# A change to a kernel

A Trainium2 kernel in raw Bass. Each change is traced through the code before it is run; then its result is given, and at the end why.

## The inputs

From the reference program:

~~~python
D_MODEL = 1024
BATCH = 1
SEQ = 1024
DEPTH = 1
DEC_BATCH = 8
DEC_SEQ = 4
PAST_LEN = 8192
PAGE_SIZE = 128
D_CONV = D_MODEL // 2
D_POOL = D_MODEL - D_CONV
D_MIX = D_CONV + D_POOL
CONV_WIDTH = 31
CONV_CTX = CONV_WIDTH - 1
CONV_HEADS = 8
POOL_WINDOWS = (2, 4, 8, 16)
N_POOL_GROUPS = len(POOL_WINDOWS)
POOL_GROUP = D_POOL // N_POOL_GROUPS
POOL_CTX = max(POOL_WINDOWS) - 1
N_MEM = 256
X_HEADS = 4
X_HEAD_DIM = D_MODEL // X_HEADS
D_FF = 4 * D_MODEL
LN_EPS = 1e-5
DN_ALPHA = (2.0 * DEPTH) ** 0.25
DN_BETA = (8.0 * DEPTH) ** -0.25
kernel_name = "hybrid_conv_pool_xattn_decoder_step"
_drawn_inputs = setup_inputs
def setup_inputs(seed: int = 0) -> dict:
    key = jax.random.key(seed)
    ks = iter(jax.random.split(key, 40))
    nrm = lambda shape, scale: jax.random.normal(next(ks), shape, jnp.float32) * scale
    d_in = 2 * D_CONV + D_POOL
    return {
        "x_prompt": nrm((BATCH, SEQ, D_MODEL), 1.0),
        "x_sample": nrm((DEC_BATCH, DEC_SEQ, D_MODEL), 1.0),
        "mem_prompt": nrm((BATCH, N_MEM, D_MODEL), 1.0),
        "cache_mem_k": nrm((DEPTH, DEC_BATCH, N_MEM, X_HEADS, X_HEAD_DIM), 1.0),
        "cache_mem_v": nrm((DEPTH, DEC_BATCH, N_MEM, X_HEADS, X_HEAD_DIM), DN_BETA),
        "state_conv": nrm((DEPTH, DEC_BATCH, CONV_CTX, D_CONV), 0.5),
        "state_pool": nrm((DEPTH, DEC_BATCH, POOL_CTX, D_POOL), 1.0),
        "w_in": nrm((DEPTH, D_MODEL, d_in), D_MODEL ** -0.5),
        "b_in": nrm((DEPTH, d_in), 0.02),
        "conv_w": nrm((DEPTH, CONV_WIDTH, D_CONV), CONV_WIDTH ** -0.5),
        "conv_b": nrm((DEPTH, D_CONV), 0.02),
        "gn_g": 1.0 + nrm((DEPTH, D_CONV), 0.02),
        "gn_b": nrm((DEPTH, D_CONV), 0.02),
        "pool_w": nrm((DEPTH, N_POOL_GROUPS, POOL_GROUP, POOL_GROUP), POOL_GROUP ** -0.5),
        "pool_scale": 1.0 + nrm((DEPTH, D_POOL), 0.1),
        "w_out": nrm((DEPTH, D_MIX, D_MODEL), D_MIX ** -0.5 * DN_BETA),
        "ln1_g": 1.0 + nrm((DEPTH, D_MODEL), 0.02),
        "ln1_b": nrm((DEPTH, D_MODEL), 0.02),
        "xq_w": nrm((DEPTH, D_MODEL, D_MODEL), D_MODEL ** -0.5),
        "xk_w": nrm((DEPTH, D_MODEL, D_MODEL), D_MODEL ** -0.5),
        "xv_w": nrm((DEPTH, D_MODEL, D_MODEL), D_MODEL ** -0.5 * DN_BETA),
        "xo_w": nrm((DEPTH, D_MODEL, D_MODEL), D_MODEL ** -0.5 * DN_BETA),
        "ln2_g": 1.0 + nrm((DEPTH, D_MODEL), 0.02),
        "ln2_b": nrm((DEPTH, D_MODEL), 0.02),
        "w1": nrm((DEPTH, D_MODEL, D_FF), D_MODEL ** -0.5),
        "b1": nrm((DEPTH, D_FF), 0.02),
        "w2": nrm((DEPTH, D_FF, D_MODEL), D_FF ** -0.5 * DN_BETA),
        "b2": nrm((DEPTH, D_MODEL), 0.02),
        "ln3_g": 1.0 + nrm((DEPTH, D_MODEL), 0.02),
        "ln3_b": nrm((DEPTH, D_MODEL), 0.02),
    }
def setup_inputs(seed=0):
    import zlib
    import numpy as np
    out = dict(_drawn_inputs(seed))
    spreads = {}
    factors = {'b_in': 2.689,
     'conv_b': 6.293,
     'gn_g': 21.4,
     'gn_b': 22.128,
     'ln1_g': 2.729,
     'ln1_b': 2.741,
     'ln2_g': 2.706,
     'ln2_b': 2.747,
     'b1': 4.62,
     'b2': 18.826,
     'ln3_g': 7.581,
     'ln3_b': 8.015,
     'pool_scale': 3.84}
    for name, (base, spread) in spreads.items():
        noise = np.random.default_rng([zlib.crc32(name.encode()), seed]).standard_normal(out[name].shape)
        drawn = base * np.exp(spread * noise) if base else spread * noise
        out[name] = __import__('jax').numpy.asarray(drawn.astype(out[name].dtype))
    for name, factor in factors.items():
        out[name] = (out[name] * factor).astype(out[name].dtype)
    return out
~~~

## The kernel

This version passes the check below. Parts that the changes do not touch are left out, as marked.

~~~python
from contextlib import ExitStack
import concourse.bass as bass
from concourse import mybir
P = 128
D = 1024
NB = D // P
TP = 1024
SB, ST = 8, 4
TS = SB * ST
T = TP + TS
D_CONV = 512
CB = D_CONV // P
# ... lines 13 to 16 left out
PCTX = 15
NMEM = 256
HEADS = 4
FF = 4096
FFG = 4
GB = FF // P // FFG
# ... lines 23 to 25 left out
CHUNKS = ((0, 384), (384, 768), (768, 1056))
# ... lines 27 to 30 left out
SLAB = NB * P
# ... lines 32 to 36 left out
S_A, S_P, S_K, S_V, S_E1, S_E2, S_XQ, S_XO, S_FF = 0, 8, 12, 20, 28, 32, 36, 44, 52
MEM_SLABS = S_E1 - S_K
NSLAB = S_FF + FFG * 2 * GB
GROWS = 3 * 2 * CB
# ... lines 41 to 66 left out
FREED, FILLED = {}, {}
_n, _f = {b: 0 for b in range(8)}, {b: 0 for b in range(8)}
for _name, _uses, _silent in STAGES:
    FREED[_name], FILLED[_name] = dict(_n), dict(_f)
# ... lines 71 to 73 left out
def decoder_step(nc, xT, memT, slabs, pool_w, params, consts, conv_state, pool_state, dec_kv,
# ... lines 75 to 81 left out
    O_XH = BASE
    O_XL = O_XH + NB * T * 4
    O_Q = O_XL + NB * T * 4
    O_W = O_Q + NB * BLK * 4
    O_KV = O_W + 6 * SLAB * 4
# ... lines 87 to 90 left out
    def at(name, shape, dt, offset):
        return nc.alloc_sbuf_tensor_at(name, shape, dt, offset=offset)
    xh = at("x_high", [P, NB, T], f32r, O_XH)
    xl = at("x_low", [P, NB, T], f32r, O_XL)
    xf = at("x_full", [P, NB, T], f32, O_XL)
    q = at("mix", [P, NB, 2, T], f32r, O_Q)
    qf = at("mix_full", [P, NB, BLK], f32, O_Q)
    mem = at("mem", [P, 2, NB, NMEM], f32r, O_KV + 16384)
    memf = at("mem_full", [P, 2, NB, NMEM], f32, O_KV + 16384)
    raw = at("w_raw", [P, 2, SLAB], f32, O_W)
    raw_slots = [raw[:, b, :].rearrange("p (a n) -> p a n", a=2) for b in range(2)]
# ... lines 102 to 107 stand in the diff
    vh = at("v_high", [P, 2, D], f32r, O_KV + 16384)
    vl = at("v_low", [P, 2, D], f32r, O_KV + 24576)
    vf = at("v_full", [P, 2, D], f32, O_KV + 24576)
    s = at("scratch", [P, 4, T], f32, O_S)
    prob = at("prob", [P, 2, HEADS * NMEM], f32, O_S)
    pth = at("prob_t_high", [P, 2, 4, 2 * P], f32r, O_S + 8192)
    ptl = at("prob_t_low", [P, 2, 4, 2 * P], f32r, O_XH)
    qz = at("dec_q", [P, NB, SB, HEADS * ST], f32, O_XH + 2 * T * 4)
# ... lines 116 to 122 left out
    s3 = at("ln3_scratch", [P, 4, T], f32, O_XH)
# ... lines 124 to 129 left out
    def col(name, i=0, n=1):
        c = COLS[name] + i
        return par[:, c:c + n] if isinstance(c, int) else par[:, bass.ds(c, n)]
    ps = [ctx.enter_context(nc.psum_tensor(f"bank{b}", [P, 512], f32)) for b in range(8)]
    sems = {}
    def sem(name):
        if name not in sems:
            sems[name] = ctx.enter_context(nc.semaphore(name))
        return sems[name]
    full = [sem(f"bank_full{b}") for b in range(8)]
    free = [sem(f"bank_free{b}") for b in range(8)]
    split_done, used = sem("split_done"), sem("slab_used")
    class Own:
# ... lines 143 to 148 left out
        def wait(self, n=None):
            self.eng.wait_ge(self.sem, self.n if n is None else n)
        def link(self, ins):
            self.done(ins)
            self.wait()
# ... lines 154 to 159 left out
    def over_blocks(ap, n=NB):
        return ap.unsqueeze(1).broadcast_to([P, n, ap.shape[-1]])
    def slab_arrived(eng, stage, n, p, c, i, last=2):
# ... lines 163 to 173 left out
    def _(sp):
# ... lines 175 to 201 left out
        for n in range(S_K, S_E1):
            k = (n - S_K) % 4
            if n < S_K + 2:
                sp.wait_ge(split_done, n - 1)
            elif n >= S_K + 4:
                sp.wait_ge(split_done, n - 3)
# ... lines 208 to 215 left out
        for c, (a, z) in enumerate(CHUNKS):
            for h in range(2):
                sp.wait_ge(sem("x_norm"), NB * (6 + c) + 4 * (h + 1))
                f = slice(4 * h, 4 * h + 4)
                sp.dma_start(yT[:, f, a:z], xf[:, f, a:z]).then_inc(sem("y_out"), 16)
# ... lines 221 to 226 left out
            sp.wait_ge(sem(f"pool_out{g}"), 32)
    @block.gpsimd
    def _(pool):
        high_done = sem("high_done")
# ... lines 231 to 244 stand in the diff
                    split(2 * i + p, p, i, MEM_SLABS if lo >= S_E1 else 0)
        def restore(b):
            pool.tensor_tensor(xf[:, b, :], xh[:, b, :].bitcast(f32), xl[:, b, :].bitcast(f32), ALU.add)\
                .then_inc(sem("x_restored"), 1)
# ... lines 249 to 256 stand in the diff
        split(0, 0, 0)
        split(1, 1, 0)
        pool.memset(qf[:, 0:CB, 0:CTX], 0.0).then_inc(sem("pad_done"), 1)
        pool.memset(qf[:, CB:NB, 0:PCTX], 0.0).then_inc(sem("pad_done"), 1)
        for i in range(CB):
            split(2 + 2 * i, 0, 1 + i)
            for b in range(6):
                pool.wait_ge(free[b], FREED["A"][b] + i + 1)
            pool.tensor_tensor(qf[:, i, CTX:EXT], s[:, 3, 0:TP], s[:, 2, 0:TP], ALU.mult).then_inc(sem("u_done"), 1)
            pool.tensor_tensor(conv_dec(i)[:, :, CTX:DEXT], by_request(s[:, 3, TP:T]), by_request(s[:, 2, TP:T]),
                               ALU.mult).then_inc(sem("u_done"), 1)
            split(3 + 2 * i, 1, 1 + i)
        splits(10, 12)
        with pool.Fori(0, MEM_SLABS // 4) as i:
            for k in range(4):
                p = k % 2
                for a in range(2):
                    pool.wait_ge(sem("mem_w_high"), 8 * i + 2 * k + a + 1)
                    pool.sem_inc(sem("slot_turned"), 1)
                    pool.tensor_tensor(halves(wl, p)[:, a], raw_slots[k][:, a], halves(wh, p)[:, a].bitcast(f32), ALU.subtract)\
                        .then_inc(split_done if a else sem("split_half"), 1)
# ... lines 278 to 283 left out
        split(30, 0, 15, MEM_SLABS)
        for b in range(4, NB):
            restore(b)
        split(31, 1, 15, MEM_SLABS)
        splits(32, 34)
        split(34, 0, 17, MEM_SLABS)
        pool.wait_ge(sem("gn_n"), CB)
# ... lines 291 to 306 stand in the diff
            restore(b)
        pool.wait_ge(sem("x_restored"), NB + 3)
        pool.memset(qz[:], 0.0).then_inc(sem("dec_q_zero"), 1)
        pool.wait_ge(sem("dec_q_zero"), 1)
        pool.wait_ge(sem("q_low"), 24)
        for h in range(HEADS):
            part = [q[:, 2 * h:2 * h + 2, j, TP:T].bitcast(f32).rearrange("p f (n t) -> p f n t", n=SB) for j in range(2)]
            pool.tensor_tensor(qz[:, 2 * h:2 * h + 2, :, h * ST:(h + 1) * ST], part[0], part[1], ALU.add)\
                .then_inc(sem("dec_q"), 1)
        for b in (6, 7):
# ... lines 317 to 340 stand in the diff
            if not (isinstance(n, int) and n == 0):
                pe.wait_ge(free[b], n)
        def product(out, w_high, w_low, x_high, x_low, first, last):
# ... lines 344 to 350 stand in the diff
                if ready:
# ... lines 352 to 375 stand in the diff
            return q[:, k, 0, a:z], q[:, k, 1, a:z]
        def pairs(stage, n0, lo, hi, parts, chunks=CHUNKS, ready=None):
            with pe.Fori(lo, hi) as i:
                for p in range(2):
                    slab(stage, n0 + 2 * i + p, p, i, parts, chunks, ready)
        def first_pair(stage, n0, parts, chunks=CHUNKS, ready=None):
# ... lines 382 to 391 left out
        with pe.Fori(0, 4) as i:
            for p in range(2):
                pe.wait_ge(sem("split_half"), 2 * i + p + 1)
                take(3 * p, FREED["K"][3 * p] + i)
                for k in range(NB):
                    if k == 4:
                        pe.wait_ge(split_done, S_K + 2 * i + p + 1)
                    w = slice(k * P, (k + 1) * P)
                    last = product(ps[3 * p][:, 0:NMEM], wh[:, p, w], wl[:, p, w], mem[:, 0, k], mem[:, 1, k], k == 0, k == 7)
                last.then_inc(used, 1)
        for i in range(4):
            for p in range(2):
                pe.wait_ge(sem("split_half"), S_V - S_K + 2 * i + p + 1)
                for mt in range(2):
# ... lines 406 to 410 left out
                    for k in range(4):
                        if mt == 0 and k == 2:
                            pe.wait_ge(split_done, S_V + 2 * i + p + 1)
                        w = slice(k * 256, (k + 1) * 256)
                        last = product(ps[b][:, o:o + 256], mem[:, 0, 4 * p + k, m], mem[:, 1, 4 * p + k, m],
                                       wh[:, p, w], wl[:, p, w], p == 0 and k == 0, p == 1 and k == 3)
                    if mt == 1:
                        last.then_inc(used, 1)
                    elif p == 1 and i % 2 == 1:
                        last.then_inc(full[b], 1)
        pe.wait_ge(sem("pool_w_in"), 16)
        for g in range(PB):
            pe.wait_ge(sem("delta_done"), 2 * (g + 1))
            for c, (a, z) in enumerate(CHUNKS):
                b = 3 * (g % 2) + c
                take(b, FREED["PM"][b] + g // 2)
                w = poolw[:, g * P:(g + 1) * P]
                zp = min(z, TP)
                last = pe.matmul(ps[b][:, 0:zp - a], w, qf[:, CB + g, PCTX + a:PCTX + zp], start=True, stop=True)
# ... lines 430 to 447 stand in the diff
                u = 3 * i + c
                b = 6 + u % 2
                take(b, FREED["GM"][b] + u // 2)
                pe.matmul(ps[b][:, 0:z - a], inv64, qf[:, i, a:z], start=True, stop=True).then_inc(full[b], 1)
        def gn_variances(i):
# ... lines 453 to 455 left out
            for c, (a, z) in enumerate(CHUNKS):
                row = 2 * (CB * c + i)
                w = col("half", GROWS - 2 - row, GROWS)
                last = pe.matmul(ps[6][0:GROWS, 0:z - a], w, qf[:, i, T + a:T + z], start=(i == 0 and c == 0),
                                 stop=(i == CB - 1 and c == 2))
            if i == CB - 1:
                last.then_inc(full[6], 1)
        def gn_spread(i):
            for c, (a, z) in enumerate(CHUNKS):
# ... lines 465 to 468 left out
                pe.matmul(ps[b][:, 0:z - a], gsel[:, row:row + 2, :], s[0:GROWS, 0, 0:z - a], start=True, stop=True).then_inc(full[b], 1)
# ... lines 470 to 484 left out
        def ln_pivot(n):
            pe.wait_ge(sem("ln_y"), n)
            for c, (a, z) in enumerate(CHUNKS):
                b = 6 + c % 2
                take(b, FREED[f"C{n}"][b] + c // 2)
                pe.matmul(ps[b][:, 0:z - a], inv128, xf[:, 0, a:z], start=True, stop=True).then_inc(full[b], 1)
        def ln_stats(n, c):
            a, z = CHUNKS[c]
            src = s3 if n == 3 else s
            pe.wait_ge(sem("inv_d_set"), 1)
            pe.wait_ge(sem("ln_d7"), 3 * (n - 1) + c + 1)
            take(c, FREED[f"T{n}"][c])
            pe.matmul(ps[c][:, 0:z - a], inv64, src[:, 0, a:z], start=True, stop=False)
            pe.matmul(ps[c][:, 0:z - a], inv64, xf[:, NB - 1, a:z], start=False, stop=True).then_inc(full[c], 1)
            pe.wait_ge(sem("ln_sq7"), 3 * (n - 1) + c + 1)
            take(3 + c, FREED[f"T{n}"][3 + c])
            pe.matmul(ps[3 + c][:, 0:z - a], inv64, src[:, 1, a:z], start=True, stop=False)
            pe.matmul(ps[3 + c][:, 0:z - a], inv64, src[:, 3, a:z], start=False, stop=True).then_inc(full[3 + c], 1)
        pe.wait_ge(sem("mix_low"), PB + CB)
        half_slab("E2", S_E2, 0, 0, 0)
# ... lines 505 to 517 stand in the diff
                b = 2 * (t % 2) + h // 2
                if h % 2 == 0:
                    take(b, FREED["ATT"][b] + t // 2)
                o = (h % 2) * NMEM
                for k in range(2):
                    f = 2 * h + k
                    tok = slice(t * P, (t + 1) * P)
                    last = product(ps[b][:, o:o + NMEM], q[:, f, 0, tok], q[:, f, 1, tok], kh[:, f, :], kl[:, f, :],
                                   k == 0, k == 1)
                if h % 2 == 1:
                    last.then_inc(full[b], 1)
        def prob_transposes(i, hh):
            for t in range(2):
# ... lines 531 to 533 left out
                for j in range(4):
                    m = (4 * hh + j) * P
                    last = pe.transpose(ps[b][:, j * P:(j + 1) * P], prob[:, t, m:m + P], ident)
                last.then_inc(full[b], 1)
        def values(i, hh):
            pe.wait_ge(sem("prob_t_low"), 2 * (2 * i + hh) + 2)
            for f in range(4):
# ... lines 541 to 543 left out
                for mt in range(2):
                    w = slice((4 * hh + f) * P, (4 * hh + f + 1) * P)
                    j = 2 * (f // 2) + mt
                    last = product(ps[b][:, (f % 2) * 2 * P:(f % 2 + 1) * 2 * P], vh[:, mt, w], vl[:, mt, w],
# ... lines 548 to 552 left out
        ROWS = HEADS * ST
# ... lines 554 to 556 left out
        def dec_scores(n):
            b = n % 4
            take(b, FREED["DEC"][b] + n // 4)
            for k in range(2):
                keys = dec_chunk(2 * n + k)
                for f in range(4):
                    last = pe.matmul(ps[b][0:ROWS, 0:NMEM], qz[:, 4 * k + f, n, :], keys[:, f * NMEM:(f + 1) * NMEM],
                                     start=(k == 0 and f == 0), stop=(k == 1 and f == 3))
                last.then_inc(sem("dec_used"), 1)
        def dec_transposes(n):
# ... lines 567 to 569 left out
            for mt in range(2):
                last = pe.transpose(ps[b][:, mt * ROWS:(mt + 1) * ROWS], dprob[:, n, mt * P:(mt + 1) * P],
                                    ident[0:ROWS, 0:ROWS])
            last.then_inc(sem("dec_pt_full"), 1)
        def dec_values(n):
# ... lines 575 to 578 left out
            for mt in range(2):
                vals = dec_chunk(2 * SB + 2 * n + mt)
                for j in range(2):
                    last = pe.matmul(ps[b + j][0:ROWS, :], dpt[:, n, mt, :], vals[:, j * 512:(j + 1) * 512],
                                     start=(mt == 0), stop=(mt == 1))
                last.then_inc(sem("dec_used"), 1)
        def dec_pick(half):
            pe.wait_ge(sem("dec_o"), 8 * (half + 1))
            heads = ident.rearrange("p (n r) -> p n r", n=4)
            for f in range(NB):
                h = f // 2
                o = f * TS + half * TS // 2
                last = pe.matmul(ps[2][:, o:o + TS // 2], dout[:, half, f * P:(f + 1) * P],
                                 heads[:, :, h * ST:(h + 1) * ST], start=True, stop=True)
            last.then_inc(sem("dec_picked"), 1)
# ... lines 594 to 615 left out
        take(2, FREED["DEC"][2] + 2)
        for n in range(1, SB):
            dec_values(n)
            if n == SB // 2:
                dec_pick(0)
        dec_pick(1)
        pe.wait_ge(sem("o_low"), 2 * 8 + 1)
# ... lines 623 to 633 stand in the diff
            def hidden_ready(c, k, g=g):
                if k == 0:
                    pe.wait_ge(sem("hidden_low"), 24 * g + 21)
                if k == NB - 1:
                    pe.wait_ge(sem("hidden_low"), 24 * g + 21 + c + 1)
            first_pair(f"W2{g}", n0 + GB, q_parts, ready=hidden_ready)
            if g < FFG - 1:
                pairs(f"W2{g}", n0 + GB, 1, 4, q_parts)
# ... lines 642 to 648 stand in the diff
        for i, (f, a, z) in enumerate(PIECES):
            act.wait_ge(sem(f"x_in{i}"), 16)
            act.copy(xh[:, f, a:z], xf[:, f, a:z]).then_inc(sem("x_high"), 1)
        act.wait_ge(sem("mem_in"), 16)
        act.copy(mem[:, 0], memf[:, 1]).then_inc(sem("mem_high"), 1)
        def keep_conv(i):
            act.wait_ge(sem("conv_done"), i + 1)
            act.wait_ge(sem(f"conv_out{i}"), 32)
            act.copy(qf[:, i, 0:T], s[:, i % 2, :]).then_inc(sem("conv_kept"), 1)
        act.wait_ge(sem("const_in"), 32)
        for i in range(CB):
# ... lines 660 to 663 left out
            for c, (a, z) in enumerate(CHUNKS):
                b = slab_arrived(act, "A", S_A + 2 * i, 0, c, i)
                act.activation(s[:, 3, a:z], ps[b][:, 0:z - a], ACT.Identity, bias=col("b_in", i)).then_inc(free[b], 1)
            for c, (a, z) in enumerate(CHUNKS):
                b = slab_arrived(act, "A", S_A + 2 * i + 1, 1, c, i)
                act.activation(s[:, 2, a:z], ps[b][:, 0:z - a], ACT.Sigmoid, bias=col("b_in", CB + i)).then_inc(free[b], 1)
# ... lines 670 to 673 left out
        def pool_inputs(g):
            p, turn = g % 2, g // 2
            for c, (a, z) in enumerate(CHUNKS):
                b = slab_arrived(act, "P", S_P + g, p, c, turn)
                zp = min(z, TP)
                ins = act.activation(qf[:, CB + g, PCTX + a:PCTX + zp], ps[b][:, 0:zp - a], ACT.Identity,
                                     bias=col("b_in", 2 * CB + g))
# ... lines 681 to 693 left out
        def slab_high(n):
            p, k, turn = n % 2, (n - S_K) % 4, (n - S_K) // 4
# ... lines 696 to 727 left out
        for g in range(PB):
            banks = [3 * (g % 2) + c for c in range(3)]
            act.wait_ge(full[banks[2]], FILLED["PM"][banks[2]] + g // 2 + 1)
            for c, (a, z) in enumerate(CHUNKS):
                b = banks[c]
                act.wait_ge(full[b], FILLED["PM"][b] + g // 2 + 1)
# ... lines 734 to 737 left out
            act.copy(q[:, CB + g, 0, :], qf[:, CB + g, T:2 * T]).then_inc(sem("mix_high"), 1)
        act.copy(gsel[:], ident[0:GROWS, 0:GROWS].unsqueeze(2).broadcast_to([GROWS, GROWS, P // 2])).then_inc(sem("gn_select"), 1)
        for i in range(CB):
# ... lines 741 to 743 left out
            act.activation(qf[:, i, T:2 * T], qf[:, i, 0:T], ACT.Square).then_inc(sem("gn_sq"), 1)
        act.wait_ge(full[6], FILLED["GV"][6] + 1)
        act.activation(s[0:GROWS, 0, 0:CHUNKS[0][1]], ps[6][0:GROWS, 0:CHUNKS[0][1]], ACT.Sqrt, bias=par[0:GROWS, COLS["eps"]:COLS["eps"] + 1])\
            .then_inc(free[6], 1)
        for i in range(CB):
            act.wait_ge(sem("gn_n"), i + 1)
            act.activation(qf[:, i, T:2 * T], qf[:, i, 0:T], ACT.Silu, scale=col("gn_g", i), bias=col("gn_b", i))\
                .then_inc(sem("gn_out"), 1)
            act.wait_ge(sem("gn_out"), i + 1)
            act.copy(q[:, i, 0, :], qf[:, i, T:2 * T]).then_inc(sem("mix_high"), 1)
        def ln(n, scr):
            for c, (a, z) in enumerate(CHUNKS):
# ... lines 756 to 807 stand in the diff
                for c, (a, z) in enumerate(CHUNKS):
                    b = slab_arrived(act, "XQ", S_XQ + 2 * i + p, p, c, i)
                    act.copy(q[:, bass.ds(2 * i + p, 1), 0, a:z], ps[b][:, 0:z - a].unsqueeze(1)).then_inc(sem("q_high"), 1)
        def prob_exp(t):
            for h in range(HEADS):
# ... lines 813 to 815 left out
                if t >= 2 and h == 0:
                    f = 4 + t % 2
                    act.wait_ge(full[f], FILLED["ATT"][f] + 2 * (t // 2))
# ... lines 819 to 822 left out
                if h % 2:
                    act.wait_ge(sem("exp_done"), 4 * t + h + 1)
                    act.sem_inc(free[b], 1)
        def prob_t_high(i, hh):
            for t in range(2):
                b = 4 + t
                act.wait_ge(full[b], FILLED["ATT"][b] + 2 * i + hh + 1)
                if i:
                    act.wait_ge(full[7], FILLED["ATT"][7] + 2 * i + hh - 1)
# ... lines 832 to 883 left out
        for g in range(FFG):
            stage, n0 = f"W1{g}", S_FF + g * 2 * GB
# ... lines 886 to 892 left out
                            act.wait_ge(sem("square"), done - 5)
                        act.activation(relu[:, p, a:z], ps[b][:, 0:z - a], ACT.Relu, bias=col("b1", GB * g + j))\
                            .then_inc(free[b], 1)
                        act.wait_ge(sem("square"), done + 1)
# ... lines 897 to 899 left out
    def _(dve):
        own = Own(dve, "dve_own")
        stt, tt, ts = dve.scalar_tensor_tensor, dve.tensor_tensor, dve.tensor_scalar
# ... lines 903 to 926 left out
        def conv(i, lo=0, hi=TAPS):
# ... lines 928 to 969 left out
        def e1_join(j):
            dve.wait_ge(sem("x_restored"), j + 1)
            m, turn = j % 2, j // 2
# ... lines 973 to 1005 left out
        dve.reciprocal(s[0:GROWS, 0, 0:CHUNKS[0][1]], s[0:GROWS, 0, 0:CHUNKS[0][1]]).then_inc(sem("gn_rstd"), 1)
        e1_join(6)
        for i in range(CB):
            for c, (a, z) in enumerate(CHUNKS):
                u = 3 * i + c
                b = 6 + u % 2
                dve.wait_ge(full[b], FILLED["GT"][b] + u // 2 + 1)
                tt(qf[:, i, a:z], qf[:, i, a:z], ps[b][:, 0:z - a], ALU.mult).then_inc(free[b], 1)
            for u in (3 * i + 1, 3 * i + 2):
                dve.wait_ge(free[6 + u % 2], FREED["GT"][6 + u % 2] + u // 2 + 1)
            dve.sem_inc(sem("gn_n"), 1)
        for i in range(CB):
            dve.wait_ge(sem("mix_high"), PB + i + 1)
            tt(q[:, i, 1, :], qf[:, i, T:2 * T], q[:, i, 0, :].bitcast(f32), ALU.subtract).then_inc(sem("mix_low"), 1)
        e1_join(7)
        dve.wait_ge(sem("k_out"), 16)
        tt(kl[:], kf[:], kh[:].bitcast(f32), ALU.subtract).then_inc(sem("kv_low"), 1)
        dve.wait_ge(sem("v_out"), 16)
        for b in (0, 1, 3, 4):
# ... lines 1025 to 1031 stand in the diff
            tt(xf[:, j, :], xf[:, j, :], scr[:, 2, :], ALU.subtract).then_inc(sem("ln_d"), 1)
            dve.wait_ge(sem("ln_d"), k)
            if j == 0:
                own.link(dve.tensor_copy(scr[:, 0, :], xf[:, j, :]))
            else:
# ... lines 1037 to 1056 stand in the diff
                x4 = xf[:, 4 * h:4 * h + 4, a:z]
                ins = tt(x4, x4, over_blocks(ps[c][:, 0:z - a], 4), ALU.subtract)
                if h == 0:
                    own.done(ins)
# ... lines 1061 to 1097 stand in the diff
                    b = 3 * (j % 2) + c
                    dve.wait_ge(free[b], freed[b] + j // 2 + 1)
                if j == 0:
                    dve.sem_inc(sem("ln_y"), 1)
                if j == 2:
                    ln_block(n, scr, 0)
# ... lines 1104 to 1112 stand in the diff
            if b == 5:
                dve.wait_ge(used, S_E2 + j // 2 + 1)
            else:
                dve.wait_ge(full[b], FILLED["E2"][b] + j // 2 + 1)
            return b
        joins(e2_arrived, FREED["E2"], 1, s, lambda j, c, a, z, y: tt(xf[:, j, a:z], xf[:, j, a:z], y, ALU.add))
# ... lines 1119 to 1126 left out
        for b in range(6):
            dve.wait_ge(free[b], FREED["XQ"][b] + 4)
        dve.sem_inc(sem("q_low"), 24)
        def maxes(t):
            if t >= 2:
                dve.wait_ge(sem("exp_done"), 4 * (t - 1))
            for j in range(2):
                b = 2 * (t % 2) + j
                dve.wait_ge(full[b], FILLED["ATT"][b] + t // 2 + 1)
                top = small[:, 8 * (t % 2) + 2 * j:8 * (t % 2) + 2 * j + 2]
                own.link(dve.reduce_max(top, ps[b][:].rearrange("p (h m) -> p h m", h=2), AX))
                ts(top, top, -SCALE, None, ALU.mult).then_inc(sem("neg_max"), 1)
# ... lines 1139 to 1205 left out
        for g in range(FFG):
            n0 = S_FF + g * 2 * GB
# ... lines 1208 to 1213 left out
                    tt(full_part, relu[:, p, a:z], relu[:, p, a:z], ALU.mult).then_inc(sem("square"), 1)
# ... lines 1215 to 1231 left out
def kernel(x_prompt, x_sample, mem_prompt, cache_mem_k, cache_mem_v, state_conv, state_pool,
# ... lines 1233 to 1241 left out
    def blocks(w, k=NB):
# ... lines 1243 to 1296 left out
~~~

## The check

Each version is built for the chip and then run in the instruction-level simulator with its race detector on. The run must end, and the outputs must be finite and agree with the reference within bounds. A version can fail by a data race, a semaphore race, a deadlock, NaN or inf, wrong values, a read of memory that it has not written, or a refusal by the build. The simulator fills memory that was never written with NaN and refuses most reads of bytes that still belong to an earlier tile.

## Change 1, to the kernel above

~~~diff
--- before.py
+++ after.py
@@ -102,6 +102,8 @@
     raw_slots += [qf[:, b:b + 2, BLK - SLAB // 2:BLK] for b in (CB, CB + 2)]
     wh = at("w_high", [P, 2, SLAB], f32r, O_W + 2 * SLAB * 4)
     wl = at("w_low", [P, 2, SLAB], f32r, O_W + 4 * SLAB * 4)
+    next_high = at("w_next_high", [P, 2, SLAB], f32r, O_KV + 16384)
+    next_low = at("w_next_low", [P, 2, SLAB], f32r, O_KV + 24576)
     kh = at("k_high", [P, NB, NMEM], f32r, O_KV)
     kl = at("k_low", [P, NB, NMEM], f32r, O_KV + 8192)
     kf = at("k_full", [P, NB, NMEM], f32, O_KV + 8192)
@@ -231,14 +233,15 @@
         one = ones[:].broadcast_to([P, SLAB])
         pool.memset(ones[:], 1.0).then_inc(sem("one_set"), 1)
         pool.wait_ge(sem("one_set"), 1)
-        def split(n, p, turn, own=0):
+        def split(n, p, turn, own=0, slots=(wh, wl), freed=None):
+            high, low = slots
             pool.wait_ge(sem(f"raw_in{p}"), 16 * (turn + 1 - own // 4))
             if not (isinstance(n, int) and n < 2):
-                pool.wait_ge(used, n - 1)
+                pool.wait_ge(used, n - 1 if freed is None else freed)
                 pool.sem_inc(sem("slot_turned"), 1)
-            pool.tensor_tensor(wh[:, p, :], raw[:, p, :], one, ALU.mult).then_inc(high_done, 1)
+            pool.tensor_tensor(high[:, p, :], raw[:, p, :], one, ALU.mult).then_inc(high_done, 1)
             pool.wait_ge(high_done, n + 1 - own)
-            pool.tensor_tensor(wl[:, p, :], raw[:, p, :], wh[:, p, :].bitcast(f32), ALU.subtract).then_inc(split_done, 1)
+            pool.tensor_tensor(low[:, p, :], raw[:, p, :], high[:, p, :].bitcast(f32), ALU.subtract).then_inc(split_done, 1)
         def splits(lo, hi):
             with pool.Fori(lo // 2, hi // 2) as i:
                 for p in range(2):
@@ -249,8 +252,13 @@
         def square_sum(n, *blocks):
             scr = s3 if n == 3 else s
             for j in blocks:
-                pool.wait_ge(sem("ln_sq"), (NB - 1) * (n - 1) + j + 1)
+                pool.wait_ge(sem("ln_sq"), (NB - 2) * (n - 1) + j + 1)
                 pool.tensor_tensor(scr[:, 1, :], scr[:, 1, :], scr[:, 3, :], ALU.add).then_inc(sem("ln_sq_used"), 1)
+        def square_sum_6(n, c):
+            scr = s3 if n == 3 else s
+            a, z = CHUNKS[c]
+            pool.wait_ge(sem("ln_sq6"), 3 * (n - 1) + c + 1)
+            pool.tensor_tensor(scr[:, 1, a:z], scr[:, 1, a:z], scr[:, 3, a:z], ALU.add).then_inc(sem("ln_sq6_used"), 1)
         def mix_low(b):
             pool.tensor_tensor(q[:, b, 1, :], qf[:, b, T:2 * T], q[:, b, 0, :].bitcast(f32), ALU.subtract)\
                 .then_inc(sem("mix_low"), 1)
@@ -291,16 +299,22 @@
         pool.memset(inv64, 1.0 / D).then_inc(sem("inv_d_set"), 1)
         square_sum(1, 1, 2)
         split(35, 1, 17, MEM_SLABS)
-        square_sum(1, 3, 4, 5, 6)
+        square_sum(1, 3, 4, 5)
         split(36, 0, 18, MEM_SLABS)
+        square_sum_6(1, 0)
+        square_sum_6(1, 1)
+        def ln_low(n, c, lo=0, hi=NB):
+            a, z = CHUNKS[c]
+            for j in range(lo, hi):
+                pool.wait_ge(sem("x_norm_high"), NB * (3 * (n - 1) + c) + j + 1)
+                pool.tensor_tensor(xl[:, j, a:z], xf[:, j, a:z], xh[:, j, a:z].bitcast(f32), ALU.subtract)\
+                    .then_inc(sem("x_norm_low"), 1)
+        ln_low(1, 0, 0, 4)
+        square_sum_6(1, 2)
+        ln_low(1, 0, 4)
         split(37, 1, 18, MEM_SLABS)
-        def ln_low(n):
-            for c, (a, z) in enumerate(CHUNKS):
-                for j in range(NB):
-                    pool.wait_ge(sem("x_norm_high"), NB * (3 * (n - 1) + c) + j + 1)
-                    pool.tensor_tensor(xl[:, j, a:z], xf[:, j, a:z], xh[:, j, a:z].bitcast(f32), ALU.subtract)\
-                        .then_inc(sem("x_norm_low"), 1)
-        ln_low(1)
+        ln_low(1, 1)
+        ln_low(1, 2)
         splits(38, 46)
         pool.wait_ge(used, S_XQ + 8)
         for b in range(NB):
@@ -317,24 +331,27 @@
             pool.wait_ge(full[b], FILLED["ATT"][b] + 8)
         pool.memset(dout[:], 0.0).then_inc(sem("dec_zero"), 1)
         splits(46, 48)
-        def splits_and_sums(n, n0, last):
-            for j in range(2, 7):
-                if n0 + 2 + j <= last:
-                    split(n0 + 2 + j, j % 2, (n0 + 2 + j) // 2, MEM_SLABS)
+        def splits_and_sums(n, n0):
+            for j in range(2, 6):
+                split(n0 + 2 + j, j % 2, (n0 + 2 + j) // 2, MEM_SLABS)
                 square_sum(n, *((1, 2) if j == 2 else (j,)))
-        splits_and_sums(2, S_XO, S_FF)
-        split(S_FF + 1, 1, S_FF // 2, MEM_SLABS)
-        ln_low(2)
-        splits(S_FF + 2, NSLAB - 4)
-        splits_and_sums(3, NSLAB - NB, NSLAB - 1)
-        for c, (a, z) in enumerate(CHUNKS):
-            pool.wait_ge(sem("ln_mean_kept"), c + 1)
-            pool.tensor_tensor(xf[:, 4:NB, a:z], xf[:, 4:NB, a:z], over_blocks(s3[:, 1, a:z], 4), ALU.subtract)\
-                .then_inc(sem("ln_pool_centred"), 1)
-            pool.wait_ge(sem("ln_pool_centred"), c + 1)
-            pool.wait_ge(sem("ln_rstd"), c + 1)
-            pool.tensor_tensor(xf[:, 6:NB, a:z], xf[:, 6:NB, a:z], over_blocks(s3[:, 2, a:z], 2), ALU.mult)\
-                .then_inc(sem("ln_pool_scaled"), 1)
+            square_sum_6(n, 0)
+        spare = (next_high, next_low)
+        splits_and_sums(2, S_XO)
+        split(S_FF, 0, S_FF // 2, MEM_SLABS, spare, S_XO + 1)
+        square_sum_6(2, 1)
+        split(S_FF + 1, 1, S_FF // 2, MEM_SLABS, spare, S_XO + 1)
+        ln_low(2, 0, 0, 4)
+        square_sum_6(2, 2)
+        ln_low(2, 0, 4)
+        ln_low(2, 1)
+        ln_low(2, 2)
+        for p in range(2):
+            split(S_FF + 2 + p, p, S_FF // 2 + 1, MEM_SLABS, freed=S_FF - 1 + p)
+        splits(S_FF + 4, NSLAB - 4)
+        splits_and_sums(3, NSLAB - NB)
+        square_sum_6(3, 1)
+        square_sum_6(3, 2)
     @block.tensor
     def _(pe):
         def take(b, n):
@@ -344,7 +361,7 @@
             pe.matmul(out, w_high, x_high, start=first, stop=False)
             pe.matmul(out, w_high, x_low, start=False, stop=False)
             return pe.matmul(out, w_low, x_high, start=False, stop=last)
-        def slab_chunk(stage, p, c, i, parts, a, z, ready, signal):
+        def slab_chunk(stage, p, c, i, parts, a, z, ready, signal, slots=(wh, wl)):
             b = 3 * p + c
             take(b, FREED[stage][b] + i)
             for k in range(NB):
@@ -352,24 +369,25 @@
                     ready(c, k)
                 w = slice(k * P, (k + 1) * P)
                 high, low = parts(k, a, z)
-                last = product(ps[b][:, 0:z - a], wh[:, p, w], wl[:, p, w], high, low, k == 0, k == NB - 1)
+                last = product(ps[b][:, 0:z - a], slots[0][:, p, w], slots[1][:, p, w], high, low, k == 0, k == NB - 1)
             last.then_inc(signal, 1)
-        def slab(stage, n, p, i, parts, chunks=CHUNKS, ready=None, after=None):
+        def slab(stage, n, p, i, parts, chunks=CHUNKS, ready=None):
             pe.wait_ge(split_done, n + 1)
             for c, (a, z) in enumerate(chunks):
                 slab_chunk(stage, p, c, i, parts, a, z, ready, used if c == len(chunks) - 1 else full[3 * p + c])
-                if after:
-                    after(c)
-        def pair_by_chunks(stage, n0, ready):
+        def pair_by_chunks(stage, n0, ready, i=0, parts=None, slots=(wh, wl), after=None):
             for c, (a, z) in enumerate(CHUNKS):
                 for p in range(2):
                     if c == 0:
                         pe.wait_ge(split_done, n0 + p + 1)
-                    slab_chunk(stage, p, c, 0, x_parts, a, z, ready if p == 0 else None, used if c == 2 else full[3 * p + c])
-        def last_pair(stage, n0, parts, n):
-            slab(stage, n0, 0, 3, parts)
-            slab(stage, n0 + 1, 1, 3, parts, after=lambda c: ln_stats(n, c - 1) if c else None)
-            ln_stats(n, 2)
+                    slab_chunk(stage, p, c, i, parts or x_parts, a, z, ready if p == 0 else None,
+                               used if c == 2 else full[3 * p + c], slots)
+                    if after and p == 0:
+                        after(c)
+        def earlier_stats(n):
+            return lambda c: ln_stats(n, c - 1) if c else None
+        def last_stats(n):
+            return lambda c: None if c else ln_stats(n, 2)
         def x_parts(k, a, z):
             return xh[:, k, a:z], xl[:, k, a:z]
         def q_parts(k, a, z):
@@ -430,18 +448,19 @@
                 if z > TP:
                     last = pe.matmul(ps[b][:, zp - a:z - a], w, pool_dec(g)[:, :, PCTX:DPEXT], start=True, stop=True)
                 last.then_inc(full[b], 1)
-        def half_slab(stage, n, p, turn, k0, after=None, blocks=(0, 1)):
+        def half_chunk(stage, p, turn, k0, m, c):
+            a, z = CHUNKS[c]
+            b = 3 * m + c
+            take(b, FREED[stage][b] + turn)
+            for k in range(4):
+                w = slice((m * 4 + k) * P, (m * 4 + k + 1) * P)
+                last = product(ps[b][:, 0:z - a], wh[:, p, w], wl[:, p, w], *q_parts(k0 + k, a, z), k == 0, k == 3)
+            last.then_inc(used if b == 5 else full[b], 1)
+        def half_slab(stage, n, p, turn, k0, blocks=(0, 1)):
             pe.wait_ge(split_done, n + 1)
             for m in blocks:
-                for c, (a, z) in enumerate(CHUNKS):
-                    b = 3 * m + c
-                    take(b, FREED[stage][b] + turn)
-                    for k in range(4):
-                        w = slice((m * 4 + k) * P, (m * 4 + k + 1) * P)
-                        last = product(ps[b][:, 0:z - a], wh[:, p, w], wl[:, p, w], *q_parts(k0 + k, a, z), k == 0, k == 3)
-                    last.then_inc(used if b == 5 else full[b], 1)
-                    if after and m == 1:
-                        after(c)
+                for c in range(3):
+                    half_chunk(stage, p, turn, k0, m, c)
         def gn_means(i):
             pe.wait_ge(sem("conv_kept"), i + 1)
             for c, (a, z) in enumerate(CHUNKS):
@@ -505,13 +524,17 @@
         ln_pivot(1)
         half_slab("E2", S_E2 + 1, 1, 1, 0)
         half_slab("E2", S_E2 + 2, 0, 2, 0)
-        half_slab("E2", S_E2 + 3, 1, 3, 0, after=lambda c: ln_stats(1, c - 1) if c else None)
-        ln_stats(1, 2)
+        pe.wait_ge(split_done, S_E2 + 4)
+        for c in range(3):
+            half_chunk("E2", 1, 3, 0, 0, c)
+            if c:
+                ln_stats(1, c - 1)
+            half_chunk("E2", 1, 3, 0, 1, c)
         def x_normed(n):
             def ready(c, k):
                 pe.wait_ge(sem("x_norm_low"), NB * (3 * (n - 1) + c) + k + 1)
             return ready
-        pair_by_chunks("XQ", S_XQ, x_normed(1))
+        pair_by_chunks("XQ", S_XQ, x_normed(1), after=last_stats(1))
         pairs("XQ", S_XQ, 1, 4, x_parts)
         def scores(t):
             for h in range(HEADS):
@@ -623,11 +646,11 @@
         first_pair("XO", S_XO, q_parts)
         ln_pivot(2)
         pairs("XO", S_XO, 1, 3, q_parts)
-        last_pair("XO", S_XO + 6, q_parts, 2)
+        pair_by_chunks("XO", S_XO + 6, None, 3, q_parts, after=earlier_stats(2))
         for g in range(FFG):
             n0 = S_FF + g * 2 * GB
             if g == 0:
-                pair_by_chunks("W10", n0, x_normed(2))
+                pair_by_chunks("W10", n0, x_normed(2), slots=(next_high, next_low), after=last_stats(2))
             else:
                 first_pair(f"W1{g}", n0, x_parts)
             pairs(f"W1{g}", n0, 1, 4, x_parts)
@@ -642,7 +665,8 @@
             else:
                 ln_pivot(3)
                 pairs(f"W2{g}", n0 + GB, 1, 3, q_parts)
-                last_pair(f"W2{g}", n0 + GB + 6, q_parts, 3)
+                pair_by_chunks(f"W2{g}", n0 + GB + 6, None, 3, q_parts, after=earlier_stats(3))
+                ln_stats(3, 2)
     @block.scalar
     def _(act):
         own = Own(act, "act_own")
@@ -756,52 +780,56 @@
                 b = 6 + c % 2
                 act.wait_ge(full[b], FILLED[f"C{n}"][b] + c // 2 + 1)
                 act.copy(scr[:, 2, a:z], ps[b][:, 0:z - a]).then_inc(free[b], 1)
-            for j in range(NB - 1):
-                act.wait_ge(sem("ln_d"), (NB - 1) * (n - 1) + j + 1)
+            for j in range(NB - 2):
+                act.wait_ge(sem("ln_d"), (NB - 2) * (n - 1) + j + 1)
                 if j >= 2:
-                    act.wait_ge(sem("ln_sq_used"), (NB - 2) * (n - 1) + j - 1)
+                    act.wait_ge(sem("ln_sq_used"), (NB - 3) * (n - 1) + j - 1)
                 act.activation(scr[:, 3 if j else 1, :], xf[:, j, :], ACT.Square).then_inc(sem("ln_sq"), 1)
-            act.wait_ge(sem("ln_sq_used"), (NB - 2) * n)
-            def square(c):
+            act.wait_ge(sem("ln_sq_used"), (NB - 3) * n)
+            def square(j, c):
                 a, z = CHUNKS[c]
-                act.wait_ge(sem("ln_d7"), 3 * (n - 1) + c + 1)
-                act.activation(scr[:, 3, a:z], xf[:, NB - 1, a:z], ACT.Square).then_inc(sem("ln_sq7"), 1)
+                act.wait_ge(sem(f"ln_d{j}"), 3 * (n - 1) + c + 1)
+                if j == 7:
+                    act.wait_ge(sem("ln_sq6_used"), 3 * (n - 1) + c + 1)
+                act.activation(scr[:, 3, a:z], xf[:, j, a:z], ACT.Square).then_inc(sem(f"ln_sq{j}"), 1)
             def mean_square(c):
                 a, z = CHUNKS[c]
                 act.wait_ge(full[c], FILLED[f"T{n}"][c] + 1)
                 act.activation(scr[:, 0, a:z], ps[c][:, 0:z - a], ACT.Square).then_inc(sem("ln_mean_sq"), 1)
-                if n == 3:
-                    act.wait_ge(full[3 + c], FILLED["T3"][3 + c] + 1)
-                    act.copy(scr[:, 1, a:z], ps[c][:, 0:z - a]).then_inc(sem("ln_mean_kept"), 1)
             def std(c):
                 a, z = CHUNKS[c]
                 act.wait_ge(sem("ln_var"), 3 * (n - 1) + c + 1)
-                act.activation(scr[:, 2, a:z], scr[:, 2, a:z], ACT.Sqrt, bias=col("eps")).then_inc(sem("ln_std"), 1)
+                y = ps[3 + c][:, 0:z - a]
+                act.activation(y, y, ACT.Sqrt, bias=col("eps")).then_inc(sem("ln_std"), 1)
             def affine(c, half):
                 a, z = CHUNKS[c]
                 for j in range(4 * half, 4 * half + 5):
                     if j < 4 * half + 4:
-                        if n == 3 and j == 6:
-                            act.wait_ge(sem("ln_pool_scaled"), c + 1)
-                        elif j % 2 == 0:
-                            act.wait_ge(sem("ln_scaled"), (4 if n < 3 else 3) * c + 12 * (n - 1) + j // 2 + 1)
+                        if j % 2 == 0:
+                            act.wait_ge(sem("ln_scaled"), 4 * c + 12 * (n - 1) + j // 2 + 1)
                         act.activation(xf[:, j, a:z], xf[:, j, a:z], ACT.Identity, scale=col(f"ln{n}_g", j),
                                        bias=col(f"ln{n}_b", j)).then_inc(sem("x_norm"), 1)
                     if j > 4 * half and n < 3:
                         act.wait_ge(sem("x_norm"), NB * (3 * (n - 1) + c) + j)
                         act.copy(xh[:, j - 1, a:z], xf[:, j - 1, a:z]).then_inc(sem("x_norm_high"), 1)
-            square(0)
-            square(1)
+            square(6, 0)
+            square(7, 0)
+            square(6, 1)
             mean_square(0)
             std(0)
-            square(2)
-            for c in range(3):
-                if c < 2:
-                    mean_square(c + 1)
-                affine(c, 0)
-                if c < 2:
-                    std(c + 1)
-                affine(c, 1)
+            square(7, 1)
+            affine(0, 0)
+            square(6, 2)
+            mean_square(1)
+            std(1)
+            affine(0, 1)
+            square(7, 2)
+            affine(1, 0)
+            mean_square(2)
+            std(2)
+            affine(1, 1)
+            affine(2, 0)
+            affine(2, 1)
         ln(1, s)
         with act.Fori(0, 4) as i:
             for p in range(2):
@@ -1025,7 +1053,7 @@
             dve.wait_ge(free[b], FREED["V"][b] + 1)
         tt(vl[:], vf[:], vh[:].bitcast(f32), ALU.subtract).then_inc(sem("kv_low"), 1)
         def ln_block(n, scr, j):
-            k = (NB - 1) * (n - 1) + j + 1
+            k = (NB - 2) * (n - 1) + j + 1
             if j == 0:
                 for b, uses in LN_MEAN.items():
                     dve.wait_ge(free[b], FREED[f"C{n}"][b] + uses)
@@ -1037,20 +1065,20 @@
                 own.link(tt(scr[:, 0, :], scr[:, 0, :], xf[:, j, :], ALU.add))
         def ln_last(n, scr, join):
             i0 = 3 * (n - 1)
-            def pivoted(c):
+            def shifted(j, c):
                 a, z = CHUNKS[c]
-                join(c, a, z)
-                tt(xf[:, NB - 1, a:z], xf[:, NB - 1, a:z], scr[:, 2, a:z], ALU.subtract).then_inc(sem("ln_d7"), 1)
+                join(j, c, a, z)
+                tt(xf[:, j, a:z], xf[:, j, a:z], scr[:, 2, a:z], ALU.subtract).then_inc(sem(f"ln_d{j}"), 1)
+                if j == 6:
+                    dve.wait_ge(sem("ln_d6"), i0 + c + 1)
+                    own.link(tt(scr[:, 0, a:z], scr[:, 0, a:z], xf[:, j, a:z], ALU.add))
             def variance(c):
                 a, z = CHUNKS[c]
                 dve.wait_ge(full[3 + c], FILLED[f"T{n}"][3 + c] + 1)
                 dve.wait_ge(sem("ln_mean_sq"), i0 + c + 1)
                 dve.wait_ge(sem("ln_d7"), i0 + c + 1)
-                if n == 3:
-                    dve.wait_ge(sem("ln_mean_kept"), c + 1)
-                tt(scr[:, 2, a:z], ps[3 + c][:, 0:z - a], scr[:, 0, a:z], ALU.subtract).then_inc(free[3 + c], 1)
-                dve.wait_ge(free[3 + c], FREED[f"T{n}"][3 + c] + 1)
-                dve.sem_inc(sem("ln_var"), 1)
+                y = ps[3 + c][:, 0:z - a]
+                tt(y, y, scr[:, 0, a:z], ALU.subtract).then_inc(sem("ln_var"), 1)
             def centre(c, h):
                 a, z = CHUNKS[c]
                 dve.wait_ge(full[c], FILLED[f"T{n}"][c] + 1)
@@ -1061,37 +1089,48 @@
                 else:
                     ins.then_inc(free[c], 1)
                     dve.wait_ge(free[c], FREED[f"T{n}"][c] + 1)
+            def invert(c):
+                a, z = CHUNKS[c]
+                dve.wait_ge(sem("ln_std"), i0 + c + 1)
+                own.link(dve.reciprocal(ps[3 + c][:, 0:z - a], ps[3 + c][:, 0:z - a]))
             def scale(c, h):
                 a, z = CHUNKS[c]
-                for j in (4 * h, 4 * h + 2)[:1 if n == 3 and h == 1 else 2]:
+                for j in (4 * h, 4 * h + 2):
                     x2 = xf[:, j:j + 2, a:z]
-                    tt(x2, x2, over_blocks(scr[:, 2, a:z], 2), ALU.mult).then_inc(sem("ln_scaled"), 1)
-            pivoted(0)
-            pivoted(1)
-            for c, (a, z) in enumerate(CHUNKS):
-                variance(c)
-                centre(c, 0)
-                if c and n < 3:
-                    centre(c, 1)
-                if c == 0:
-                    pivoted(2)
-                dve.wait_ge(sem("ln_std"), i0 + c + 1)
-                own.link(dve.reciprocal(scr[:, 2, a:z], scr[:, 2, a:z]))
-                if n == 3:
-                    own.wait()
-                    dve.sem_inc(sem("ln_rstd"), 1)
-                scale(c, 0)
-                if c == 0 and n < 3:
-                    centre(c, 1)
-                if n == 3:
-                    dve.wait_ge(sem("ln_pool_centred"), c + 1)
-                scale(c, 1)
+                    tt(x2, x2, over_blocks(ps[3 + c][:, 0:z - a], 2), ALU.mult).then_inc(sem("ln_scaled"), 1)
+                if h == 1:
+                    dve.wait_ge(sem("ln_scaled"), 12 * (n - 1) + 4 * (c + 1))
+                    dve.sem_inc(free[3 + c], 1)
+            shifted(6, 0)
+            shifted(7, 0)
+            shifted(6, 1)
+            variance(0)
+            centre(0, 0)
+            invert(0)
+            scale(0, 0)
+            shifted(7, 1)
+            centre(0, 1)
+            scale(0, 1)
+            shifted(6, 2)
+            variance(1)
+            centre(1, 0)
+            invert(1)
+            scale(1, 0)
+            shifted(7, 2)
+            centre(1, 1)
+            scale(1, 1)
+            variance(2)
+            centre(2, 0)
+            centre(2, 1)
+            invert(2)
+            scale(2, 0)
+            scale(2, 1)
         def joins(arrived, freed, n, scr, add):
             def join(j, c, a, z):
                 b = arrived(j, c)
                 add(j, c, a, z, ps[b][:, 0:z - a]).then_inc(free[b], 1)
                 return b
-            for j in range(NB - 1):
+            for j in range(NB - 2):
                 for c, (a, z) in enumerate(CHUNKS):
                     join(j, c, a, z)
                 for c in range(3):
@@ -1104,9 +1143,9 @@
                     ln_block(n, scr, 1)
                 if j >= 2:
                     ln_block(n, scr, j)
-            def join_last(c, a, z):
-                b = join(NB - 1, c, a, z)
-                dve.wait_ge(free[b], freed[b] + (NB - 1) // 2 + 1)
+            def join_last(j, c, a, z):
+                b = join(j, c, a, z)
+                dve.wait_ge(free[b], freed[b] + j // 2 + 1)
             ln_last(n, scr, join_last)
         def e2_arrived(j, c):
             b = 3 * (j % 2) + c
~~~

### Trace

1. The hunks, in order.
   - New names `next_high` and `next_low`, [P, 2, SLAB] f32r, at O_KV+16384 and O_KV+24576.
   - `split` takes `slots` and `freed`.
   - Pool square sums cover blocks 1 to 5. Block 6 goes by chunk, with `ln_sq6` and `ln_sq6_used`.
   - Pool order changes around LN1, LN2 and LN3; the LN3 centring and scaling on pool is removed.
   - PE: `pair_by_chunks` gains i, parts, slots and after, and `last_pair` goes. `half_chunk` is split out, and E2 slab 35, the XO and W23 last pairs and the stats interleave by chunk.
   - ACT: `square(j, c)`, in-place Sqrt in ps[3+c], new order.
   - DVE: `shifted(j, c)`, variance and reciprocal in ps[3+c], `free[3+c]` given after the scaling, joins loop over six blocks.

2. Spare slots. Each is 2·1024·4 = 8192 bytes, exactly the bytes of `vh` and `vl`, so no space is added. The first writer is `split(S_FF, 0, S_FF // 2, MEM_SLABS, spare, S_XO + 1)`, which waits `used` >= 45, and `split(51)` before it already waited `used` >= 50. Slab 44 follows `values` and the decoder work on PE, and matmuls complete in program order, so no V read is open. Lines 116 to 122, which place `relu` and some decoder buffers, are left out, so an alias there cannot be judged. Among printed names only `mem` and V share the bytes, and both are dead.

3. Who reads which copy? PE reads slabs 52 and 53 with `slots=(next_high, next_low)` after `split_done` >= 53 and 54. Slabs 54 and 55 go to wh/wl with `freed=S_FF - 1 + p`: 51 means slab 50 (half 0) is finished, 52 means slab 51 (half 1). `splits(56, 112)` starts with `used` >= 55, so slab 54 has left half 0. For n = 52, `high_done` waits 52+1-16 = 37, the next count in pool's unchanged sequence. Nothing is overwritten early.

4. Slab range for LN3: NSLAB = 52+4·2·8 = 116. The loop ends at 112, then j = 2..5 splits 112..115. LN2 gives 48..51, after which 52 and 53 are explicit. Every slab is split once.

5. Square counts. ACT makes six full-width squares (j = 0..5), and pool waits 6(n-1)+j+1. Pool adds blocks 1..5, five increments, and ACT waits 5(n-1)+j-1 and finally 5n. For n = 2: `ln_sq` 7..12, `ln_sq_used` 6..10. Could square(7, c) overwrite `scr[:, 3]` before pool has added block 6? It waits `ln_sq6_used` 3(n-1)+c+1. The same wait puts the sum in `scr[:, 1]` before `ln_sq7`, which PE awaits. The mean sum has block 6 because `own.link` finishes before `shifted(7, c)` increments `ln_d7`.

6. PE order in the last E2 slab: bank 0, bank 3, bank 1, stats 0, bank 4, bank 2, stats 1, bank 5. Bank 5 increments `used` to 36, which `e2_arrived` awaits for j = 7; banks 0 to 4 use `full`. The XO pair gives the same sequence, with `used` 51 at bank 2 and 52 at bank 5. These are the stage's existing silent last chunks, and the sums of increments are unchanged.

7. Is there a cycle in LN1? Stats 0 needs d6, d7, sq6, the pool sum and sq7 of chunk 0. DVE makes the first two from banks 0 and 3, ACT's first two squares follow, and pool's `square_sum_6(1, 0)` comes after `split(36)`, which needs only `used` >= 35. Then variance(0), std(0), invert(0), scale(0, 0). `shifted(7, 1)` needs bank 4, issued right after stats 0. ACT square(7, 1) follows, and `square_sum_6(1, 1)` has its input from square(6, 1), issued before std(0). Stats 1 can run.

8. Middle part. Pool waits on high blocks 0..3 of chunk 0, from affine(0, 0), before the chunk 2 sum. ACT issues affine(0, 0) and then square(6, 2); DVE `shifted(6, 2)` follows scale(0, 1) and needs bank 2, issued before stats 1. std(1) needs variance(1), then affine(0, 1) gives pool the rest. PE's XQ bank 0 product needs those lows, split 36 and free[0] from centre(0, 1). Only then does it run stats 2.

9. Last part. Stats 2 needs sq7(2). ACT has square(7, 2) before affine(1, 0), and DVE has `shifted(7, 2)` after scale(1, 0), which needs std(1) only. mean_square(2) sits after affine(1, 0), and DVE variance(2) after scale(1, 1). Bank 3's XQ chunk waits free[3], given after scale(0, 1), and `split(37)`, which follows the low half of chunk 0. No edge goes backwards.
   LN2 has the same shape: split 52 precedes W10's first wait, and split 53 needs only `square_sum_6(2, 1)` before it. In LN3 nothing follows the pool sums, and `ln_stats(3, 2)` stands at the end.

10. PSUM in place. The DVE subtract and the scale multiplies each have one PSUM input, fp32 output is allowed, and ACT may read and write PSUM. Order on bank 3+c: PE `full`, DVE with `ln_var`, ACT with `ln_std`, DVE reciprocal with `own.link`, DVE scaling. Release: `ln_scaled` >= 12(n-1)+4(c+1), then one `sem_inc(free[3 + c])`, again one increment per bank as before. On bank c, variance waits `ln_mean_sq` before centre reads, so ACT and DVE do not meet. Collisions on a bank and quadrant, as the Trainium skill's PSUM page describes, are shut out.

11. Same-engine hazards on DVE. scale(c, 0) reads centre(c, 0)'s output: `own.done(ins)` is covered by the wait within invert's link. centre(c, 1) waits `free[c]` before scale(c, 1). centre(c, 1) over blocks 4..7 follows the waits on `ln_d6` and `ln_d7`. Square readers of blocks 6 and 7 are finished, since `full[3+c]` depends on `ln_sq7`.

12. xl and xf share bytes. `ln_low` has rewritten chunk 0 before PE stats 2 reads xf block 7, in chunk 2 only, and DVE is on other chunks or other blocks. ACT reads each xf block before `x_norm_high`. The affine order is still chunk by chunk, so the `x_norm` thresholds for `yT` hold: 4 per half, 8 per chunk. `ln_scaled` in LN3 starts from 24, matching 12(n-1).

13. Removed names: `ln_mean_kept`, `ln_rstd`, `ln_pool_centred` and `ln_pool_scaled` lose both waits and increments. `half_slab` lost a parameter before `blocks`; a caller may stand in left-out lines, and the printed calls pass neither.

14. Weighing: counts, banks and the three-engine chain all close. The riskiest access is pool's write of slab 52 over V, closed by `used` >= 45 and the earlier `used` >= 50, with the unseen placement of `relu` the remaining doubt. The forecast is that the version will pass.

Verdict before the run: it passes the check (chance of passing: 86 in 100).

### Result

The version passed the check. It also gave the right result on a Trainium2 chip.

## Why change 1 passed

A near version failed with a data race:

~~~text
RaceCondition: Single-core race (core 0)
WRITE(w_next_low_60) without proper synchronization with prior op READ(scratch_67) which is DVE instruction #541, but this WRITE is only synchronized with DVE instructions through #539.
Prior Instruction I-9672 : DVE TensorTensor wait:S[ln_d7]>=4 out=[dt.float32@bank3_set:[[512, 128], [1, 384]]] in=[dt.float32@bank3_set:[[512, 128], [1, 384]], dt.float32@scratch_67_set:[[4224, 128], [1, 384]]] op=AluOpType.subtract  update:S[ln_var]++1
[cut]
~~~

From that version to this one:

~~~diff
--- before.py
+++ after.py
@@ -103,6 +103,6 @@
     wh = at("w_high", [P, 2, SLAB], f32r, O_W + 2 * SLAB * 4)
     wl = at("w_low", [P, 2, SLAB], f32r, O_W + 4 * SLAB * 4)
-    next_high = at("w_next_high", [P, 2, SLAB], f32r, O_KV + 4 * T * 4)
-    next_low = at("w_next_low", [P, 2, SLAB], f32r, O_KV + 4 * T * 4 + 2 * SLAB * 4)
+    next_high = at("w_next_high", [P, 2, SLAB], f32r, O_KV + 16384)
+    next_low = at("w_next_low", [P, 2, SLAB], f32r, O_KV + 24576)
     kh = at("k_high", [P, NB, NMEM], f32r, O_KV)
     kl = at("k_low", [P, NB, NMEM], f32r, O_KV + 8192)
~~~

The easiest place to break was the placement of the spare pair. `next_high` and `next_low` take 2·1024·4 = 8192 bytes each per partition, at `O_KV + 16384` and `O_KV + 24576`. They end at O_KV+32768, exactly where `vl` ends. V is dead by then, because slab 51's split, earlier on Pool, waits for `used` to reach 50.

The near version started at 4·1056·4 = 16896. Its `next_low` covered 25088 to 33280, which is 512 bytes past V's end. The message names the scratch read by the DVE subtract that waits on `ln_d7` >= 4, so this is LN2's `variance(0)` reading `scr[:, 0]`. `O_S` is not printed; scratch likely begins at O_KV+32768. The racing write is then likely the `low` write of `split(S_FF + 1, 1, ...)`, since half 1 holds the last 4096 bytes. That split waits for its raw data, `used`, `high_done` and the block 6 squares. None of these waits for the DVE variance read. The near and passing versions differ only in the two offsets, so the placement keeps the unordered write off scratch. The rule comes from the code's offsets and the message: a write into bytes that another engine still reads needs a wait that covers that read.

The trace in hindsight. Step 2 decided it: it placed the spares on exactly the bytes of `vh` and `vl` and found the old readers finished. It did not check where the pair ends against scratch, whose offset `O_S` is left out, so the very risk that the near version shows was closed only by implication. The doubt it left about `relu` and the decoder buffers rested on left-out lines. The pass settles it for the checker, and the right result on the chip agrees. Steps 5 to 12, on counts, bank order and the three-engine chain, recount correctly. Step 13's doubt about unseen callers of `half_slab` is settled too, since the version built and ran.

To carry over. When a new buffer is laid by fixed offset over dead data, compute its end as well as its start, and check it against the next live buffer. An overrun of 512 bytes is a race if no wait covers that neighbour's reader.
